# A change to a kernel

A Trainium2 kernel in Tile for eight cores. Each change is traced through the code before it is run; then its result is given, and at the end why.

## The inputs

From the reference program:

~~~python
D_MODEL = 2048
BATCH = 1
SEQ = 512
DEPTH = 1
PLE_DIM = 256
ATTN_WIDTH = D_MODEL // 2
CONV_WIDTH = D_MODEL - ATTN_WIDTH
HEAD_DIM = 64
N_Q_HEADS = ATTN_WIDTH // HEAD_DIM
N_KV_HEADS = 4
GQA_GROUP = N_Q_HEADS // N_KV_HEADS
KV_WIDTH = N_KV_HEADS * HEAD_DIM
WINDOW = 128
BLOCK = 128
ROT_DIM = HEAD_DIM // 4
ROPE_THETA = 500000.0
CONV_K = 3
CONV_GROUPS = 16
EPS = 1e-6
NEG_INF = -1e30
SEG_WIDTHS = (ATTN_WIDTH, KV_WIDTH, KV_WIDTH, ATTN_WIDTH,
              CONV_WIDTH, CONV_WIDTH, CONV_WIDTH, CONV_WIDTH)
IN_WIDTH = sum(SEG_WIDTHS)
SPLITS = [int(v) for v in np.cumsum(SEG_WIDTHS)[:-1]]
kernel_name = "hymba_swa_sink_shortconv_ple"
_drawn_inputs = setup_float32
def setup_float32(seed: int = 0) -> dict:
    key = jax.random.key(0)
    ks = jax.random.split(key, 16)
    f32 = jnp.float32
    nrm = lambda k, shape, scale: jax.random.normal(k, shape, f32) * scale
    return {
        "x": nrm(ks[0], (BATCH, SEQ, D_MODEL), 1.0),
        "p": nrm(ks[1], (DEPTH, BATCH, SEQ, PLE_DIM), 1.0),
        "norm_gain": 1.0 + nrm(ks[2], (DEPTH, D_MODEL), 0.02),
        "w_in": nrm(ks[3], (DEPTH, D_MODEL, IN_WIDTH), D_MODEL ** -0.5),
        "q_norm_gain": 1.0 + nrm(ks[4], (DEPTH, HEAD_DIM), 0.02),
        "k_norm_gain": 1.0 + nrm(ks[5], (DEPTH, HEAD_DIM), 0.02),
        "attn_sinks": nrm(ks[6], (DEPTH, N_Q_HEADS), 0.5),
        "conv_w": nrm(ks[7], (DEPTH, CONV_K, CONV_WIDTH), CONV_K ** -0.5),
        "w_out": nrm(ks[8], (DEPTH, D_MODEL, D_MODEL), D_MODEL ** -0.5),
        "ple_gate_norm_gain": 1.0 + nrm(ks[9], (DEPTH, D_MODEL), 0.02),
        "w_ple_gate": nrm(ks[10], (DEPTH, D_MODEL, D_MODEL), D_MODEL ** -0.5),
        "b_ple_gate": nrm(ks[11], (DEPTH, D_MODEL), 0.01),
        "w_ple_proj": nrm(ks[12], (DEPTH, PLE_DIM, D_MODEL), PLE_DIM ** -0.5),
        "ple_norm_gain": 1.0 + nrm(ks[13], (DEPTH, D_MODEL), 0.02),
    }
def setup_float32(seed=0):
    import zlib
    import numpy as np
    out = dict(_drawn_inputs(seed))
    spreads = {}
    factors = {'norm_gain': 3.79,
     'q_norm_gain': 180.33,
     'k_norm_gain': 154.707,
     'attn_sinks': 200.0,
     'ple_gate_norm_gain': 200.0,
     'b_ple_gate': 200.0,
     'ple_norm_gain': 200.0}
    for name, (base, spread) in spreads.items():
        noise = np.random.default_rng([zlib.crc32(name.encode()), seed]).standard_normal(out[name].shape)
        drawn = base * np.exp(spread * noise) if base else spread * noise
        out[name] = __import__('jax').numpy.asarray(drawn.astype(out[name].dtype))
    for name, factor in factors.items():
        out[name] = (out[name] * factor).astype(out[name].dtype)
    return out
def setup_inputs():
    return {k: jnp.asarray(v).astype(jnp.bfloat16) for k, v in setup_float32(0).items()}
~~~

## The kernel

This version passes the check below.

~~~python
import numpy as np
import ml_dtypes
import concourse.bass as bass
from concourse import mybir
BF = mybir.dt.bfloat16
F16 = mybir.dt.float16
F32 = mybir.dt.float32
AF = mybir.ActivationFunctionType
OP = mybir.AluOpType
ET = mybir.EngineType
AX = mybir.AxisListType
EPS = 1e-6
NEG = -1e30
GROUPS = [list(range(8))]
def input_shard_spec():
    return {}
def _tables():
    half = 8
    inv = np.power(np.float32(500000.0), -np.arange(half, dtype=np.float32) * np.float32(2.0) / np.float32(16.0))
    ang = np.arange(512, dtype=np.float32)[:, None] * inv.astype(np.float32)[None, :]
    c, s = np.cos(ang), np.sin(ang)
    rope = np.concatenate([c, c, -s, s], axis=1).astype(np.float32)
    rope = rope.reshape(4, 128, 32)
    rope = np.stack([rope[[0, 0, 1]], rope[[1, 2, 3]]]).transpose(0, 2, 1, 3)
    q = np.arange(128)[:, None]
    k = np.arange(128)[None, :]
    cur = np.where(k <= q, 0.0, NEG)
    m0 = np.concatenate([np.full((128, 128), NEG), cur], axis=1)
    m1 = np.concatenate([np.where(k > q, 0.0, NEG), cur], axis=1)
    mask = np.stack([m0, m1]).astype(np.float32)
    flag = np.stack([np.zeros((128, 1)), np.ones((128, 1))]).astype(np.float32)
    return np.ascontiguousarray(rope).reshape(256, 3, 32), mask.reshape(256, 256), flag.reshape(256, 1)
def kernel(tc, ins, outs):
    nc = tc.nc
    out = outs[0][0]
    x = ins["x"][0]
    p_in = ins["p"][0, 0]
    w_in = ins["w_in"][0]
    w_out = ins["w_out"][0]
    w_gate = ins["w_ple_gate"][0]
    w_proj = ins["w_ple_proj"][0]
    rope_np, mask_np, flag_np = _tables()
    rope_d = nc.inline_tensor(rope_np, name="rope_tab")
    mask_d = nc.inline_tensor(mask_np, name="mask_tab")
    flag_d = nc.inline_tensor(flag_np, name="flag_tab")
    id16_d = nc.inline_tensor(np.eye(128, dtype=np.float16), name="id16_tab")
    idbf_d = nc.inline_tensor(np.eye(128).astype(ml_dtypes.bfloat16), name="idbf_tab")
    id32_d = nc.inline_tensor(np.eye(128, dtype=np.float32), name="id32_tab")
    with (
        tc.sbuf_pool(name="cst", bufs=1) as cp,
        tc.sbuf_pool(name="big", bufs=1) as bp,
        tc.sbuf_pool(name="wrk", bufs=2) as wp,
        tc.psum_pool(name="psA", bufs=4) as pA,
        tc.psum_pool(name="psB", bufs=2) as pB,
        tc.psum_pool(name="psT", bufs=2) as pT,
    ):
        id16 = cp.tile([128, 128], F16, name="id16")
        idbf = cp.tile([128, 128], BF, name="idbf")
        id32 = cp.tile([128, 128], F32, name="id32")
        gn16 = cp.tile([16, 128], BF, name="gn16")
        rope = cp.tile([128, 3, 32], F32, name="rope")
        mask = cp.tile([128, 2, 256], F32, name="mask")
        flag = cp.tile([128, 1], F32, name="flag")
        qg = cp.tile([128, 64], BF, name="qg")
        kg = cp.tile([128, 64], BF, name="kg")
        sink = cp.tile([128, 4], BF, name="sink")
        convw = cp.tile([128, 2, 3], BF, name="convw")
        pgg = cp.tile([128, 2], BF, name="pgg")
        bgate = cp.tile([128, 256], BF, name="bgate")
        eg = cp.tile([128, 256], BF, name="eg")
        xc = [bp.tile([128, 2048], BF, name=f"xc{b}") for b in range(3)]
        wq = [bp.tile([128, 8, 256], BF, name=f"wq{i}") for i in range(2)]
        wkv = bp.tile([128, 16, 128], BF, name="wkv")
        wz = [bp.tile([128, 16, 256], BF, name=f"wz{i}") for i in range(5)]
        wpj = bp.tile([128, 2, 256], BF, name="wpj")
        pt = bp.tile([128, 4, 256], BF, name="pt")
        xs = bp.tile([128, 4, 256], BF, name="xs")
        mixa = [bp.tile([128, 2, 128], BF, name=f"mixa{n}") for n in range(2)]
        mixA = [bp.tile([128, 8, 2, 128], BF, name=f"mixA{n}") for n in range(2)]
        mixc = [bp.tile([128, 2, 128], BF, name=f"mixc{n}") for n in range(2)]
        mixC = [bp.tile([128, 8, 2, 128], BF, name=f"mixC{n}") for n in range(2)]
        x2g = [bp.tile([128, 2, 128], BF, name=f"x2g{c}") for c in range(4)]
        x2G = [bp.tile([128, 8, 2, 128], BF, name=f"x2G{c}") for c in range(4)]
        stat = bp.tile([128, 8], F32, name="stat")
        statA = bp.tile([128, 8, 8], F32, name="statA")
        ob = [bp.tile([128, 256], BF, name=f"ob{c}") for c in range(4)]
        oall = [bp.tile([128, 8, 256], BF, name=f"oall{c}") for c in range(4)]
        hT = bp.tile([128, 16, 384], F16, name="hT")
        w_v = w_in.rearrange("(a p) c -> p a c", p=128)
        with (
            tc.collective(
                replica_groups=GROUPS,
                shared_outs=[t[:] for t in (*mixA, *mixC, *x2G, statA, *oall)],
                sems=13,
            ) as cc,
            tc.manual_schedule(engines={ET.PE, ET.SP, ET.Pool}),
        ):
            sems = iter(cc.sems)
            def allgather(dst, src, pattern):
                s = next(sems)
                inc = cc.remote_dma_broadcast_einops(dst, src, remote_sem=s, repeat=pattern)
                cc.wait_inc(s, inc, acquire=[dst])
            def ag_fm(dst, src):
                allgather(dst[:].rearrange("p r s f -> p r (s f)"), src[:].rearrange("p s f -> p (s f)"), "R p f -> S p R f")
            def after(dma, inst, why):
                tc.add_manual_dep(
                    dma.ins, inst.ins.name,
                    mybir.DependencyInfo(mybir.DependencyClass.Sync, mybir.DependencyReason.DATA),
                    reason=why,
                )
            nc.scalar.dma_start(out=idbf[:], in_=idbf_d[:, :])
            nc.scalar.dma_start(out=gn16[:], in_=ins["norm_gain"][0].rearrange("(j p) -> j p", p=128))
            nc.scalar.dma_start(out=id16[:], in_=id16_d[:, :])
            pid = nc.sync.partition_id()
            grp = pid // 2
            half = pid % 2
            nc.sync.dma_start(out=xc[1][:], in_=x[bass.ds(half * 256, 128), :])
            def ld_w(dst, lo, hi, col, width):
                return nc.sync.dma_start(out=dst, in_=w_v[:, lo:hi, bass.ds(col, width)])
            ld_w(wq[0][:], 0, 8, grp * 256, 256)
            nc.sync.dma_start(out=xc[2][:], in_=x[bass.ds(half * 256 + 128, 128), :])
            ld_w(wq[1][:], 8, 16, grp * 256, 256)
            nc.sync.dma_start(out=xc[0][:], in_=x[bass.ds(half * 128, 128), :])
            ld_w(wkv[:, :, 0:64], 0, 16, 1024 + grp * 64, 64)
            ld_w(wkv[:, :, 64:128], 0, 16, 1280 + grp * 64, 64)
            nc.sync.dma_start(out=rope[:], in_=rope_d[bass.ds(half * 128, 128), :, :])
            nc.sync.dma_start(out=qg[:], in_=ins["q_norm_gain"][0:1, :].to_broadcast([128, 64]))
            nc.sync.dma_start(out=kg[:], in_=ins["k_norm_gain"][0:1, :].to_broadcast([128, 64]))
            nc.sync.dma_start(out=sink[:], in_=ins["attn_sinks"][0:1, bass.ds(grp * 4, 4)].to_broadcast([128, 4]))
            cbase = [2560 + 1024, 2560 + 2048, 1536, 2560 + 3072, 2560]
            def ld_z(i):
                for k in range(2):
                    ld_w(wz[i][:, k * 8:k * 8 + 8, :], k * 8, k * 8 + 8, cbase[i] + grp * 256, 256)
            ld_z(0)
            nc.sync.dma_start(out=mask[:, 0, :], in_=mask_d[bass.ds(half * 128, 128), :])
            nc.sync.dma_start(out=mask[:, 1, :], in_=mask_d[128:256, :])
            nc.sync.dma_start(out=flag[:], in_=flag_d[bass.ds(half * 128, 128), :])
            ld_z(1)
            with nc.allow_non_contiguous_dma("tiny per-partition vectors"):
                for s in range(2):
                    nc.sync.dma_start(
                        out=convw[:, s, :],
                        in_=ins["conv_w"][0][:, bass.ds(grp * 256 + s * 128, 128)].rearrange("k c -> c k"),
                    )
                nc.sync.dma_start(
                    out=pgg[:], in_=ins["ple_gate_norm_gain"][0][bass.ds(pid * 256, 256)].rearrange("(s p) -> p s", s=2)
                )
            ld_z(2)
            ld_z(3)
            ld_z(4)
            nc.sync.dma_start(out=xs[:], in_=x[:, bass.ds(pid * 256, 256)].rearrange("(c p) d -> p c d", p=128))
            nc.sync.dma_start(out=pt[:], in_=p_in.rearrange("(a p) d -> p a d", p=128))
            nc.sync.dma_start(out=wpj[:], in_=w_proj[:, bass.ds(pid * 256, 256)].rearrange("(a p) d -> p a d", p=128))
            wo_v = w_out[:, bass.ds(pid * 256, 256)].rearrange("(a p) c -> p a c", p=128)
            wo = [bp.tile([128, 2048], BF, name=f"xc{i + 1}")[:].rearrange("p (a c) -> p a c", a=8) for i in range(2)]
            for k in range(2):
                nc.sync.dma_start(out=wo[k], in_=wo_v[:, k * 8:k * 8 + 8, :])
            nc.sync.dma_start(out=id32[:], in_=id32_d[:, :])
            nc.sync.dma_start(out=bgate[:], in_=ins["b_ple_gate"][0:1, bass.ds(pid * 256, 256)].to_broadcast([128, 256]))
            nc.sync.dma_start(out=eg[:], in_=ins["ple_norm_gain"][0:1, bass.ds(pid * 256, 256)].to_broadcast([128, 256]))
            warm = cp.tile([128, 512], BF, name="warm")
            nc.gpsimd.memset(warm[:], 0.0)
            act0 = cp.tile([128, 1], F32, name="act0")
            nc.scalar.activation(act0[:], warm[:, 0:1], AF.Tanh)
            nhalf = cp.tile([128, 8], F32, name="nhalf")
            nc.gpsimd.memset(nhalf[:], -0.5)
            def rsqrt(dst, ss, scale, n, eps=EPS):
                t = wp.tile([128, 8], F32, name="rsq_t")
                nc.vector.tensor_scalar(t[:, :n], ss, scale, eps, OP.mult, OP.add)
                nc.gpsimd.tensor_tensor(dst, t[:, :n], nhalf[:, :n], OP.pow)
            for i in range(12):
                wps = pA.tile([128, 512], F32, name="a")
                nc.tensor.matmul(wps[:], lhsT=warm[:, 0:128], rhs=warm[:], start=True, stop=True)
            gps = pT.tile([128, 16], BF, name="tp")
            nc.tensor.transpose(gps[:], gn16[:], idbf[0:16, 0:16])
            gnT = cp.tile([128, 16], F32, name="gnT")
            nc.vector.tensor_copy(gnT[:], gps[:])
            def h_block(b):
                h16 = wp.tile([128, 2048], F16, name="h16")
                ss = wp.tile([128, 2], F32, name="ss")
                nc.scalar.activation(h16[:, 0:1024], xc[b][:, 0:1024], AF.Square, accum_out=ss[:, 0:1])
                nc.vector.tensor_tensor_reduce(
                    h16[:, 1024:2048], xc[b][:, 1024:2048], xc[b][:, 1024:2048], 1.0, 0.0, OP.mult, OP.add, ss[:, 1:2]
                )
                st = wp.tile([128, 1], F32, name="st")
                nc.vector.tensor_tensor(st[:], ss[:, 0:1], ss[:, 1:2], OP.add)
                rinv = wp.tile([128, 1], F32, name="rinv")
                rsqrt(rinv[:], st[:], 1.0 / 2048.0, 1)
                for k in range(2):
                    nc.vector.tensor_scalar(
                        h16[:, k * 1024:k * 1024 + 1024], xc[b][:, k * 1024:k * 1024 + 1024], rinv[:], None, OP.mult
                    )
                for k in range(2):
                    tph = pT.tile([128, 8, 128], F16, name="tp")
                    for a in range(8):
                        nc.tensor.transpose(tph[:, a, :], h16[:, (k * 8 + a) * 128:(k * 8 + a + 1) * 128], id16[:])
                    bs = slice(b * 128, (b + 1) * 128)
                    if k == 0:
                        nc.vector.tensor_tensor(
                            hT[:, 0:8, bs], tph[:], gnT[:, 0:8].unsqueeze(2).to_broadcast([128, 8, 128]), OP.mult
                        )
                    else:
                        for a in range(8):
                            nc.scalar.activation(hT[:, 8 + a, bs], tph[:, a, :], AF.Copy, scale=gnT[:, 8 + a:9 + a])
            def tok_proj(z, b, w, n):
                for a in range(16):
                    nc.tensor.matmul(z, lhsT=hT[:, a, b * 128:(b + 1) * 128], rhs=w(a), start=(a == 0), stop=(a == 15))
            def wqa(a):
                return wq[a // 8][:, a % 8, :]
            qf = bp.tile([128, 2, 4, 64], F32, name="qf")
            kf = bp.tile([128, 3, 1, 64], F32, name="kf")
            v16 = bp.tile([128, 3, 64], F16, name="v16")
            def q_block(n):
                zq = pA.tile([128, 256], F32, name="a")
                tok_proj(zq[:], n + 1, wqa, 256)
                nc.scalar.copy(qf[:, n].rearrange("p h d -> p (h d)"), zq[:])
            def kv_block(b):
                zk = pA.tile([128, 128], F32, name="a")
                tok_proj(zk[:], b, lambda a: wkv[:, a, :], 128)
                nc.scalar.copy(kf[:, b, 0, :], zk[:, 0:64])
                nc.scalar.copy(v16[:, b, :], zk[:, 64:128])
            h_block(1)
            q_block(0)
            h_block(2)
            q_block(1)
            h_block(0)
            kv_block(1)
            kv_block(2)
            kv_block(0)
            sinkf = cp.tile([128, 4], F32, name="sinkf")
            nc.vector.tensor_copy(sinkf[:], sink[:])
            def norm_rope(src, gain, C, n, r0, post, dst):
                m = C * n
                sq = wp.tile([128, C, n, 64], F32, name=f"nr_sq{n}", bufs=1)
                nc.vector.tensor_tensor(sq[:], src, src, OP.mult)
                sv = wp.tile([128, 8], F32, name="nr_ss")
                nc.vector.tensor_reduce(sv[:, 0:m].rearrange("p (c h) -> p c h", h=n), sq[:], AX.X, OP.add)
                rv = wp.tile([128, 8], F32, name="nr_r")
                rsqrt(rv[:, 0:m], sv[:, 0:m], post / 64.0, m, post * EPS)
                nrm = wp.tile([128, m, 64], F32, name=f"nr_n{n}", bufs=1)
                nc.vector.tensor_tensor(
                    nrm[:], src.rearrange("p c h d -> p (c h) d"), rv[:, 0:m].unsqueeze(2).to_broadcast([128, m, 64]), OP.mult
                )
                nc.vector.tensor_tensor(nrm[:], nrm[:], gain[:].unsqueeze(1).to_broadcast([128, m, 64]), OP.mult)
                nv = nrm[:].rearrange("p (c h) d -> p c h d", h=n)
                nc.scalar.copy(dst[:, :, :, 16:64], nv[:, :, :, 16:64])
                t1 = wp.tile([128, C, n, 16], F32, name=f"nr_t1{n}")
                t2 = wp.tile([128, C, n, 16], F32, name=f"nr_t2{n}")
                rc = rope[:, r0:r0 + C, 0:16].unsqueeze(2).to_broadcast([128, C, n, 16])
                r1 = rope[:, r0:r0 + C, 16:24].unsqueeze(2).to_broadcast([128, C, n, 8])
                r2 = rope[:, r0:r0 + C, 24:32].unsqueeze(2).to_broadcast([128, C, n, 8])
                nc.vector.tensor_tensor(t1[:], nv[:, :, :, 0:16], rc, OP.mult)
                nc.vector.tensor_tensor(t2[:, :, :, 0:8], nv[:, :, :, 8:16], r1, OP.mult)
                nc.vector.tensor_tensor(t2[:, :, :, 8:16], nv[:, :, :, 0:8], r2, OP.mult)
                nc.vector.tensor_tensor(dst[:, :, :, 0:16], t1[:], t2[:], OP.add)
            q16 = bp.tile([128, 2, 4, 64], F16, name="q16")
            k16 = bp.tile([128, 3, 2, 64], F16, name="k16")
            norm_rope(qf[:], qg, 2, 4, 1, 64.0, q16[:])
            norm_rope(kf[:], kg, 3, 1, 0, 1.0, k16[:, :, 0:1, :])
            nc.scalar.copy(k16[:, :, 1, :], k16[:, :, 0, :])
            def proj(i, s, lo, hi, z):
                for a in range(16):
                    nc.tensor.matmul(
                        z, lhsT=wz[i][:, a, s * 128:(s + 1) * 128], rhs=hT[:, a, lo:hi], start=(a == 0), stop=(a == 15)
                    )
            ccs = bp.tile([128, 2, 258], F32, name="ccs")
            u = bp.tile([128, 2, 258], F32, name="u")
            for s in range(2):
                z = pB.tile([128, 258], F32, name="mm")
                proj(0, s, 126, 384, z[:])
                nc.scalar.copy(ccs[:, s, :], z[:])
            qT = bp.tile([128, 2, 2, 128], F16, name="qT")
            tq = pT.tile([128, 8, 128], F16, name="tp")
            for n in range(2):
                for hp in range(2):
                    nc.tensor.transpose(
                        tq[:, n * 2 + hp, :], q16[:, n, 2 * hp:2 * hp + 2, :].rearrange("p h d -> p (h d)"), id16[:]
                    )
            nc.scalar.copy(qT[:].rearrange("p n h t -> p (n h) t"), tq[:, 0:4, :])
            kT = bp.tile([128, 3, 128], F16, name="kT")
            tk = pT.tile([128, 8, 128], F16, name="tp")
            for b in range(3):
                nc.tensor.transpose(tk[:, b, :], k16[:, b].rearrange("p h d -> p (h d)"), id16[:])
            nc.vector.tensor_copy(kT[:], tk[:, 0:3, :])
            def u_part(s):
                z = pB.tile([128, 258], F32, name="mm")
                proj(1, s, 126, 384, z[:])
                nc.vector.tensor_tensor(u[:, s, :], z[:], ccs[:, s, :], OP.mult)
            u_part(0)
            scs = {}
            for n in range(2):
                for hh in range(2):
                    scs[n, hh] = pA.tile([128, 2, 256], F32, name="a")
                for hp in range(2):
                    for hh in range(2):
                        hs = slice(hh * 64, (hh + 1) * 64)
                        nc.tensor.matmul(
                            scs[n, hh][:, hp, :], lhsT=qT[hs, n, hp, :],
                            rhs=kT[hs, n:n + 2, :].rearrange("p b t -> p (b t)"), start=True, stop=True,
                        )
            def softmax(n):
                ep = wp.tile([128, 2048], F16, name="h16")[:].rearrange("p (i h k) -> p i h k", i=2, h=4)
                e, pr = ep[:, 0], ep[:, 1]
                mx = wp.tile([128, 4], F32, name="mx")
                nm = wp.tile([128, 4], F32, name="nm")
                sm4 = wp.tile([128, 4, 256], F32, name="sm4", bufs=1)
                se = wp.tile([128, 4], F32, name="se")
                sk = wp.tile([128, 4], F32, name="sk")
                for h in range(4):
                    nc.vector.tensor_tensor_reduce(
                        sm4[:, h, :], scs[n, h % 2][:, h // 2, :], mask[:, n, :], 1.0, sinkf[:, h:h + 1],
                        OP.add, OP.max, mx[:, h:h + 1],
                    )
                nc.vector.tensor_scalar(nm[:], mx[:], -1.0, None, OP.mult)
                nc.vector.tensor_tensor(sk[:], sinkf[:], mx[:], OP.subtract)
                for h in range(4):
                    nc.scalar.activation(e[:, h, :], sm4[:, h, :], AF.Exp, bias=nm[:, h:h + 1], accum_out=se[:, h:h + 1])
                nc.scalar.activation(sk[:], sk[:], AF.Exp)
                nc.vector.tensor_tensor(se[:], se[:], sk[:], OP.add)
                nc.vector.reciprocal(se[:], se[:])
                for h in range(4):
                    nc.vector.tensor_scalar(pr[:, h, :], e[:, h, :], se[:, h:h + 1], None, OP.mult)
                return pr
            prs = [softmax(n) for n in range(2)]
            u_part(1)
            nc.vector.tensor_scalar(u[:, :, 0:2], u[:, :, 0:2], flag[:], None, OP.mult)
            cv = bp.tile([128, 2, 256], F32, name="cv")
            for s in range(2):
                nc.vector.tensor_scalar(cv[:, s, :], u[:, s, 2:258], convw[:, s, 2:3], None, OP.mult)
                nc.vector.scalar_tensor_tensor(cv[:, s, :], u[:, s, 1:257], convw[:, s, 1:2], cv[:, s, :], OP.mult, OP.add)
                nc.vector.scalar_tensor_tensor(cv[:, s, :], u[:, s, 0:256], convw[:, s, 0:1], cv[:, s, :], OP.mult, OP.add)
            def silu2(z, dst):
                t = wp.tile([128, 256], F32, name="silu_t")
                nc.scalar.activation(t[:], z[:], AF.Tanh, scale=0.5)
                nc.vector.scalar_tensor_tensor(dst, t[:], 1.0, z[:], OP.add, OP.mult)
            sga = bp.tile([128, 2, 256], F32, name="sga")
            sgc = bp.tile([128, 2, 256], F32, name="sgc")
            def gate_proj(i, s, dst):
                z = pB.tile([128, 256], F32, name="mm")
                proj(i, s, 128, 384, z[:])
                silu2(z, dst[:, s, :])
            gate_proj(2, 0, sga)
            gate_proj(2, 1, sga)
            def pt_blocks(n, pr):
                tp = pT.tile([128, 2, 2, 2, 128], F16, name="tp")
                for h in range(4):
                    for b in range(2):
                        nc.tensor.transpose(tp[:, b, h % 2, h // 2, :], pr[:, h, b * 128:(b + 1) * 128], id16[:])
                pTs = wp.tile([128, 2, 2, 256], F16, name="pTs")
                nc.scalar.copy(pTs[:].rearrange("p b h t -> p (b h t)"), tp[:].rearrange("p b h k t -> p (b h k t)"))
                return pTs
            def pv(n, pTs):
                av = pA.tile([128, 2, 128], F32, name="a")
                for hh in range(2):
                    hs = slice(hh * 64, (hh + 1) * 64)
                    for b in range(2):
                        nc.tensor.matmul(
                            av[hs, :, :].rearrange("p k t -> p (k t)"), lhsT=v16[:, n + b, :], rhs=pTs[:, b, hh, :],
                            start=(b == 0), stop=(b == 1),
                        )
                nc.vector.scalar_tensor_tensor(
                    mixa[n][:], av[:], 0.5, sga[:, :, n * 128:(n + 1) * 128], OP.mult, OP.mult
                )
                ag_fm(mixA[n], mixa[n])
            pts0 = pt_blocks(0, prs[0])
            gate_proj(3, 0, sgc)
            pv(0, pts0)
            pts1 = pt_blocks(1, prs[1])
            gate_proj(3, 1, sgc)
            pv(1, pts1)
            nc.vector.scalar_tensor_tensor(sgc[:], sgc[:], 0.5, cv[:], OP.mult, OP.mult)
            for n in range(2):
                zcb = pB.tile([128, 2, 128], F32, name="mm")
                for s in range(2):
                    proj(4, s, (n + 1) * 128, (n + 2) * 128, zcb[:, s, :])
                nc.vector.tensor_tensor(mixc[n][:], zcb[:], sgc[:, :, n * 128:(n + 1) * 128], OP.mult)
                ag_fm(mixC[n], mixc[n])
            pT_all = bp.tile([128, 2, 512], BF, name="pT_all")
            tpp = pT.tile([128, 8, 128], BF, name="tp")
            for c in range(4):
                for a in range(2):
                    nc.tensor.transpose(tpp[:, a * 4 + c, :], pt[:, c, a * 128:(a + 1) * 128], idbf[:])
            nc.scalar.copy(pT_all[:].rearrange("p a t -> p (a t)"), tpp[:].rearrange("p a t -> p (a t)"))
            e_sb = bp.tile([128, 4, 256], F32, name="e_sb")
            for c in range(4):
                ze = pB.tile([128, 256], F32, name="mm")
                for a in range(2):
                    nc.tensor.matmul(
                        ze[:], lhsT=pT_all[:, a, c * 128:(c + 1) * 128], rhs=wpj[:, a, :], start=(a == 0), stop=(a == 1)
                    )
                ej = wp.tile([128, 256], F32, name="ej")
                nc.scalar.activation(ej[:], ze[:], AF.Square, accum_out=stat[:, c:c + 1])
                nc.scalar.copy(e_sb[:, c, :], ze[:])
            ORDER = (0, 2, 1, 3)
            x2t = bp.tile([128, 4, 256], F32, name="x2t")
            z2s = {}
            for c in ORDER:
                z2s[c] = pA.tile([128, 2, 128], F32, name="a")
                for s in range(2):
                    nc.tensor.matmul(
                        z2s[c][:, s, :], lhsT=xs[:, c, s * 128:(s + 1) * 128], rhs=idbf[:],
                        start=(s == 0), stop=False, skip_group_check=True,
                    )
            def out_part(c, k, mixX):
                for s in range(2):
                    for a in range(8):
                        m = nc.tensor.matmul(
                            z2s[c][:, s, :], lhsT=wo[k][:, a, s * 128:(s + 1) * 128],
                            rhs=mixX[c % 2][:, 2 * (a // 2) + c // 2, a % 2, :],
                            start=False, stop=(k == 1 and a == 7), skip_group_check=True,
                        )
                return m
            for c in ORDER:
                m = out_part(c, 0, mixA)
            wg_v = w_gate[:, bass.ds(pid * 256, 256)].rearrange("(a p) c -> p a c", p=128)
            wg = [bp.tile([128, 8, 256], BF, name=f"wq{i}") for i in range(2)]
            for k in range(2):
                d = nc.sync.dma_start(out=wg[k][:], in_=wg_v[:, k * 8:k * 8 + 8, :])
                if k == 0:
                    after(d, m, "the gate weights queue behind the mix exchange")
            x2fs = {}
            for c in ORDER:
                out_part(c, 1, mixC)
                z2 = z2s[c]
                for s in range(2):
                    nc.vector.tensor_scalar(x2g[c][:, s, :], z2[:, s, :], pgg[:, s:s + 1], None, OP.mult)
                x2f = wp.tile([128, 2, 128], F32, name="x2f", bufs=4)
                nc.scalar.copy(x2f[:], z2[:])
                x2fs[c] = x2f
                ag_fm(x2G[c], x2g[c])
            for c in ORDER:
                zt = pB.tile([128, 256], F32, name="mm")
                for s in range(2):
                    nc.tensor.transpose(zt[:, s * 128:(s + 1) * 128], x2fs[c][:, s, :], id32[:])
                ej = wp.tile([128, 256], F32, name="ej")
                nc.scalar.activation(ej[:], zt[:], AF.Square, accum_out=stat[:, 4 + c:5 + c])
                nc.vector.tensor_copy(x2t[:, c, :], zt[:])
            allgather(statA[:], stat[:], "R p f -> S p R f")
            ssum = cp.tile([128, 8], F32, name="ssum")
            nc.vector.tensor_reduce(ssum[:], statA[:].rearrange("p r f -> p f r"), AX.X, OP.add)
            rst = cp.tile([128, 8], F32, name="rst")
            rsqrt(rst[:], ssum[:], 1.0 / 2048.0, 8)
            for c in ORDER:
                eh = e_sb[:, c, :]
                nc.vector.tensor_scalar(eh, eh, rst[:, c:c + 1], 0.5, OP.mult, OP.mult)
                nc.vector.tensor_tensor(eh, eh, eg[:], OP.mult)
                nc.vector.tensor_tensor(x2t[:, c, :], eh, x2t[:, c, :], OP.add)
            for c in ORDER:
                zg = pA.tile([128, 256], F32, name="a")
                for a in range(16):
                    nc.tensor.matmul(
                        zg[:], lhsT=x2G[c][:, a // 2, a % 2, :], rhs=wg[a // 8][:, a % 8, :], start=(a == 0), stop=(a == 15)
                    )
                gt = wp.tile([128, 256], F32, name="gt")
                nc.vector.scalar_tensor_tensor(gt[:], zg[:], rst[:, 4 + c:5 + c], bgate[:], OP.mult, OP.add)
                nc.scalar.activation(gt[:], gt[:], AF.Tanh, scale=0.5)
                nc.vector.tensor_tensor(gt[:], gt[:], e_sb[:, c, :], OP.mult)
                nc.vector.tensor_tensor(ob[c][:], gt[:], x2t[:, c, :], OP.add)
                allgather(oall[c][:], ob[c][:], "R p f -> S p R f")
                nc.sync.dma_start(
                    out=out[c * 128:(c + 1) * 128, :],
                    in_=oall[c][:].rearrange("p r f -> p (r f)"),
                )
~~~

## The check

Each version is built for the chip and then run in the instruction-level simulator with its race detector on. The run must end, and the outputs must be finite and agree with the reference within bounds. A version can fail by a data race, a semaphore race, a deadlock, NaN or inf, wrong values, a read of memory that it has not written, or a refusal by the build. The simulator fills memory that was never written with NaN and refuses most reads of bytes that still belong to an earlier tile. Tile gives a tile its slot at its first write; tiles of one tag take their slots in the order in which the code first writes them, while other ready work may be reordered; a deadlock over slots is found when the kernel is built. The race detector takes semaphore waits and drains, with what follows from them, as order. Queue order serves between TensorE's matmuls and transposes, except in the row-tile case below; on another engine it does not order a compute instruction's write after an earlier compute instruction's read, whatever the distance. It also counts as data races, when nothing orders them, two engines on one PSUM bank and 32-partition quadrant, reads included; two matmuls from different row tiles of one tiling mode into one bank and quadrant; and two Pool instructions in which different Q7 cores both read or both write the same 16 partitions, the cores being counted from each operand's start partition. A wait on an engine's compute instruction covers its earlier compute instructions. Most reads of SBUF or PSUM bytes last written under another tensor's name are refused, padding included.

## Change 1, to the kernel above

~~~diff
--- before.py
+++ after.py
@@ -2,6 +2,7 @@
 import ml_dtypes
 import concourse.bass as bass
 from concourse import mybir
+from concourse.replica_groups import CoreAddress, get_dma_mask_from_physical, logical_to_physical_core_id
 BF = mybir.dt.bfloat16
 F16 = mybir.dt.float16
 F32 = mybir.dt.float32
@@ -100,6 +101,21 @@
                 s = next(sems)
                 inc = cc.remote_dma_broadcast_einops(dst, src, remote_sem=s, repeat=pattern)
                 cc.wait_inc(s, inc, acquire=[dst])
+            def gather0(dst, src):
+                sem = next(sems)
+                for arm in tc.SwitchCoreId([ET.Pool]):
+                    me = arm.logical % 8
+                    base = arm.logical - me
+                    def phys(r):
+                        return logical_to_physical_core_id(base + r, arm.node_id_4)
+                    to = CoreAddress.from_physical(phys(0))
+                    cc.remote_dma(
+                        dst[:, me, :], src[:], remote_sem=sem, pid=to.pnc, routing_id=to.rid,
+                        dma_engine_mask=get_dma_mask_from_physical(phys(me), phys(0)),
+                    )
+                    if me == 0:
+                        total = sum(get_dma_mask_from_physical(phys(r), phys(0)).bit_count() for r in range(8))
+                        cc.wait_inc(sem, total, acquire=[dst[:]])
             def ag_fm(dst, src):
                 allgather(dst[:].rearrange("p r s f -> p r (s f)"), src[:].rearrange("p s f -> p (s f)"), "R p f -> S p R f")
             def after(dma, inst, why):
@@ -415,9 +431,7 @@
             wg_v = w_gate[:, bass.ds(pid * 256, 256)].rearrange("(a p) c -> p a c", p=128)
             wg = [bp.tile([128, 8, 256], BF, name=f"wq{i}") for i in range(2)]
             for k in range(2):
-                d = nc.sync.dma_start(out=wg[k][:], in_=wg_v[:, k * 8:k * 8 + 8, :])
-                if k == 0:
-                    after(d, m, "the gate weights queue behind the mix exchange")
+                nc.sync.dma_start(out=wg[k][:], in_=wg_v[:, k * 8:k * 8 + 8, :])
             x2fs = {}
             for c in ORDER:
                 out_part(c, 1, mixC)
@@ -456,7 +470,7 @@
                 nc.scalar.activation(gt[:], gt[:], AF.Tanh, scale=0.5)
                 nc.vector.tensor_tensor(gt[:], gt[:], e_sb[:, c, :], OP.mult)
                 nc.vector.tensor_tensor(ob[c][:], gt[:], x2t[:, c, :], OP.add)
-                allgather(oall[c][:], ob[c][:], "R p f -> S p R f")
+                gather0(oall[c], ob[c])
                 nc.sync.dma_start(
                     out=out[c * 128:(c + 1) * 128, :],
                     in_=oall[c][:].rearrange("p r f -> p (r f)"),
~~~

### Trace

1. The diff in order.
 - An import: `CoreAddress`, `get_dma_mask_from_physical`, `logical_to_physical_core_id`.
 - New helper `gather0(dst, src)`: takes one semaphore from `sems`, switches on core id on the Pool engine, sends `src` into `dst[:, me, :]` of the core at rank 0, and waits only in the arm `me == 0`.
 - The `after(d, m, ...)` edge is removed from the first load of `wg` (pool `bp`, tag `wq0`).
 - The final `allgather(oall[c][:], ob[c][:], ...)` becomes `gather0(oall[c], ob[c])`, four calls, on SBUF tiles `oall0..3` of [128, 8, 256] BF. The output DMA on `nc.sync` is unchanged.

2. The semaphore count. `sems=13`. Consumers in code order: `mixA` 2, `mixC` 2, `x2G` 4, `statA` 1, `oall` 4, which make 13. `gather0` calls `next(sems)` once, outside the arms, so all cores pick the same index per call. The iterator is not exhausted and no semaphore serves two gathers.

3. Does the removal of `after` let a weight load land on live bytes? `wg[0]` takes tag `wq0` with one buffer, whose earlier tile is read by `q_block(0)` and `q_block(1)` through `wqa`. The new tile's first write is the DMA, and Tile gives the slot only after the old tile's release, which depends on all its accessors. The removed edge ran from the last `out_part(c, 0, mixA)` matmul, which reads `wo[0]` and `mixA`, neither of which is `wq`. Its reason string speaks of queueing behind the mix exchange. On SP the load now follows the loads of `id32`, `bgate` and `eg` and waits for the `wq` readers, which depend on none of SP's later transfers. The readers of `wg` in the `zg` matmuls still get the load's completion wait. Closed.

4. Shapes and indices of the send. `dst` is the tile, and `dst[:, me, :]` is [128, 256]; `src[:]` is `ob[c][:]`, [128, 256] BF. For `me` = 0 the target is bytes 0 to 511 of each partition of `oall[c]`, for `me` = 3 bytes 1536 to 2047, for `me` = 7 bytes 3584 to 4095. The slots are disjoint and together cover 4096 bytes. Core r computed columns r*256 onwards (`pid * 256`), so `"p r f -> p (r f)"` puts them in order. Both ends are SBUF, which a DMA may touch.

5. Can the wait on rank 0 pass early or never? `total` sums, over r = 0..7, the bit count of `get_dma_mask_from_physical(phys(r), phys(0))`; each sender passes exactly that mask for its own `me`. The sum agrees with the sends if each engine in the mask posts one increment. The Trainium skill's DMA page says that a DMA's participating engines finish independently and the semaphore counts them, so only the full count shows that all data landed. The wait asks for the full sum, with nothing else on that semaphore. The body of `cc.remote_dma` is not printed, so the increment per engine cannot be confirmed further.

6. Does the source survive the send? `ob[c]` has one tile per c, `ob0` to `ob3`, and each is written once by the `tensor_tensor` add. Nothing writes it afterwards, so a late read of the source finds the same data. The send follows that add through Tile's dependency on `src`.

7. Could a sender reach rank 0 before its `oall[c]` is free? The tag `oall{c}` has one tile and no earlier owner in `bp`, and it is in `shared_outs`. No earlier reader exists on rank 0 for a remote write to overtake.

8. Does rank 0's output DMA follow the data? The read of `oall[c]` on SP comes after `cc.wait_inc(..., acquire=[dst[:]])` in program order, and the acquire names the whole tile. On rank 0 the bytes are therefore landed before the store to `out`.

9. Now ranks 1 to 7. Take `me` = 1, c = 0. Its arm issues a single `cc.remote_dma` whose destination core is `CoreAddress.from_physical(phys(0))`; the address is in rank 0's SBUF. `if me == 0` is false, so no wait. Who writes `oall0` on rank 1? The removed `allgather` did, by a broadcast from each of eight cores. Now every sender's `to` is rank 0: for `me` = 0, 1, 4, 7 alike. No other line of the kernel writes `oall`. The tile on rank 1 holds no byte ever written.

10. Is that tile read on rank 1? `nc.sync.dma_start(out=out[c * 128:(c + 1) * 128, :], in_=oall[c][:]...)` sits outside the arms and has no condition, so it runs on all eight cores. For c = 0, 2, 1, 3 in `ORDER`, ranks 1 to 7 copy [128, 2048] of unwritten SBUF to their `out`. The stated rule fills unwritten memory with NaN, so all four row blocks of `out` become NaN on those ranks. Even their own 256 columns are missing, since `ob[c]` is not copied locally.

11. Does any line excuse those ranks? `input_shard_spec` returns an empty dict, and no printed line names rank 0 as the sole holder of the output. The earlier code wrote the full result on every rank. Whether the comparison looks at rank 0 alone is not printed; rank 0's own result would be complete by steps 4, 5 and 8.

12. Weighing. The `wg` edge, the semaphore count and rank 0's gather close. What remains is certain on every schedule: seven ranks store never-written `oall` into `out`. No compute engine touches these bytes, so the fault should show as NaN in the outputs, with a refusal of the unwritten read as the near alternative. A pass would need the check to ignore ranks 1 to 7. The forecast is NaN in an output.

Verdict before the run: it produces NaN or inf (chance of passing: 42 in 100).

### Result

The version read memory that it had not written, or went out of bounds.

~~~text
concourse.bass_interp.WorkerFailure: Worker process crashed during simulation: 2 (exit code 1), 3 (exit code 1), 4 (exit code 1), 5 (exit code 1), 6 (exit code 1), 7 (exit code 1), 8 (exit code 1)
Worker 2 raised RuntimeError: Attempt to read data for sbuf tensor oall0_162 (id: 56) accessed memory that's uninitialized
(The other workers' errors are in this exception's `raised`, and on stderr.)
~~~

## Why change 1 failed

Another version passed the same check. Against the failing version:

~~~diff
--- before.py
+++ after.py
@@ -101,9 +101,9 @@
                 s = next(sems)
                 inc = cc.remote_dma_broadcast_einops(dst, src, remote_sem=s, repeat=pattern)
                 cc.wait_inc(s, inc, acquire=[dst])
-            def gather0(dst, src):
+            def gather0(dst, src, rows):
                 sem = next(sems)
-                for arm in tc.SwitchCoreId([ET.Pool]):
+                for arm in tc.SwitchCoreId([ET.Pool, ET.SP]):
                     me = arm.logical % 8
                     base = arm.logical - me
                     def phys(r):
@@ -116,6 +116,7 @@
                     if me == 0:
                         total = sum(get_dma_mask_from_physical(phys(r), phys(0)).bit_count() for r in range(8))
                         cc.wait_inc(sem, total, acquire=[dst[:]])
+                        nc.sync.dma_start(out=rows, in_=dst[:].rearrange("p r f -> p (r f)"))
             def ag_fm(dst, src):
                 allgather(dst[:].rearrange("p r s f -> p r (s f)"), src[:].rearrange("p s f -> p (s f)"), "R p f -> S p R f")
             def after(dma, inst, why):
@@ -470,8 +471,4 @@
                 nc.scalar.activation(gt[:], gt[:], AF.Tanh, scale=0.5)
                 nc.vector.tensor_tensor(gt[:], gt[:], e_sb[:, c, :], OP.mult)
                 nc.vector.tensor_tensor(ob[c][:], gt[:], x2t[:, c, :], OP.add)
-                gather0(oall[c], ob[c])
-                nc.sync.dma_start(
-                    out=out[c * 128:(c + 1) * 128, :],
-                    in_=oall[c][:].rearrange("p r f -> p (r f)"),
-                )
+                gather0(oall[c], ob[c], out[c * 128:(c + 1) * 128, :])
~~~

In the failing version `gather0` gives every sender one destination, `to = CoreAddress.from_physical(phys(0))`, so `oall0` is filled only in rank 0's SBUF. The removed `allgather` had filled it on all eight cores.

The store `nc.sync.dma_start(out=out[c * 128:(c + 1) * 128, :], in_=oall[c][:]...)` still stood after the switch, with no condition. Ranks 1 to 7 therefore read a tile that no core had written. `cc.wait_inc` in the arm `me == 0` announces a count only there, and for the other ranks the join makes up the difference, so no wait held them.

`ORDER` begins with 0, hence `oall0` first. Seven workers, 2 to 8, crashed; likely worker 1 is rank 0, the one that did not.

The deciding rule is the stated check that a read of unwritten memory is refused, and the message confirms it. The third hunk removes the common store, the second puts `nc.sync.dma_start(out=rows, ...)` into the `me == 0` arm, and the first adds `ET.SP` to the switch and the parameter `rows`. This cures the read.

On a chip ranks 1 to 7 would store leftover SBUF bytes into `out` (not run). Whether anyone uses those copies, no printed line settles.

The trace in hindsight. The place and cause were right, the manner was not: the run was refused at the read. Steps 9 and 10 decided it, finding that no line writes `oall` on ranks 1 to 7 and that the store there is unconditional. Step 10 is false in "all four row blocks of `out` become NaN on those ranks": worker 2 was stopped at its read of `oall0`. Step 12 is false in "the fault should show as NaN in the outputs"; it held the refusal as the alternative. The doubt in step 11 is settled: the passing version stores only on rank 0, so the check does not need the other seven results. Step 5 rested on the unprinted body of `cc.remote_dma`; the pass with the same `total` supports it.

To carry over. When an all-to-all gather is replaced by sends to one core, check every later read of the gathered buffer for a condition that keeps the other cores from it.
